# A change to a kernel

A Trainium2 kernel in raw Bass. Each change is traced through the code before it is run; then its result is given, and at the end why.

## The inputs

From the reference program:

~~~python
D_MODEL = 1024
BATCH = 1
SEQ = 256
DEPTH = 1
ATTN_HEAD_DIM = 64
ATTN_Q_HEADS = 16
ATTN_KV_HEADS = 2
ATTN_GROUP = ATTN_Q_HEADS // ATTN_KV_HEADS
ATTN_WIDTH = ATTN_Q_HEADS * ATTN_HEAD_DIM
ATTN_KV_WIDTH = ATTN_KV_HEADS * ATTN_HEAD_DIM
WINDOW = 128
ATTN_BLOCK = 128
HGRN_EXPAND = 128
HGRN_HEADS = D_MODEL // HGRN_EXPAND
HGRN_K = HGRN_EXPAND
HGRN_V = D_MODEL // HGRN_HEADS
HGRN_KEY_WIDTH = HGRN_HEADS * HGRN_K
HGRN_WIDTH = HGRN_HEADS * HGRN_V
CHUNK = 64
FFN_HIDDEN = -(-(8 * D_MODEL) // (3 * 256)) * 256
EPS = 1e-6
NEG_INF = -1e30
IN_SPLITS = (ATTN_WIDTH, ATTN_KV_WIDTH, ATTN_KV_WIDTH,
             HGRN_KEY_WIDTH, HGRN_KEY_WIDTH, HGRN_WIDTH, HGRN_WIDTH,
             D_MODEL, D_MODEL)
IN_WIDTH = sum(IN_SPLITS)
D_MIX = D_MODEL
SSD_WIDTH = D_MIX // 2
ATTN_WIDTH_2 = D_MIX - SSD_WIDTH
SSD_HEAD_DIM = 64
SSD_HEADS = SSD_WIDTH // SSD_HEAD_DIM
SSD_GROUPS = 2
SSD_HPG = SSD_HEADS // SSD_GROUPS
SSD_STATE = 128
SSD_CONV = 4
SSD_CHUNK = CHUNK
def setup_inputs(seed=0):
    out = dict(first_inputs(seed))
    for name, value in second_inputs(seed + 1).items():
        if name != "x":
            out[name + "_2"] = value
    return out
def setup_inputs(seed=0):
    import zlib
    import numpy as np
    out = dict(_drawn_inputs(seed))
    spreads = {}
    factors = {'b_in': 5.032,
     'attn_sinks': 8.0,
     'hgrn_lb_logits': 8.0,
     'hgrn_norm_g': 3.268,
     'norm_mix_w_2': 2.731,
     'ssd_conv_b_2': 8.0,
     'ssd_norm_w_2': 3.632,
     'norm_ffn_w_2': 3.052,
     'd_skip_2': 21.665}
    for name, (base, spread) in spreads.items():
        noise = np.random.default_rng([zlib.crc32(name.encode()), seed]).standard_normal(out[name].shape)
        drawn = base * np.exp(spread * noise) if base else spread * noise
        out[name] = __import__('jax').numpy.asarray(drawn.astype(out[name].dtype))
    for name, factor in factors.items():
        out[name] = (out[name] * factor).astype(out[name].dtype)
    return out
~~~

## The kernel

This version passes the check below. Parts that the changes do not touch are left out, as marked.

~~~python
from contextlib import ExitStack
import concourse.bass as bass
from concourse import mybir
F32 = mybir.dt.float32
F32R = mybir.dt.float32r
BF16 = mybir.dt.bfloat16
U32 = mybir.dt.uint32
ACT = mybir.ActivationFunctionType
ALU = mybir.AluOpType
AX_X = mybir.AxisListType.X
P = 128
D = 1024
KD = D // P
T = 256
TB = T // P
DH = 64
C = 64
FF = 2816
# ... lines 19 to 24 left out
W = 512
# ... lines 26 to 33 left out
def cm_tiles(bank=0):
    return [("cm", bank + m, m * P) for m in range(4)]
def tm_tiles(off, width, bank=2):
# ... lines 37 to 42 left out
for _i in range(2):
# ... lines 44 to 53 left out
NF = FF // 256
for _i in range(NF):
# ... lines 56 to 59 left out
GROUPS["v2"] = group("w_in_2", [(2568, W)], tm_tiles(0, W), "DD", "P1")
UNITS = [(1, 0, 0, 8, 1), (1, 0, 8, 8, 1), (1, 1, 0, 4, 2), (1, 1, 4, 4, 2), (1, 1, 8, 4, 2), (1, 1, 12, 4, 2),
         (2, 0, 0, 8, 1), (2, 1, 0, 4, 2), (2, 1, 4, 4, 2)]
# ... lines 63 to 73 stand in the diff
RES = {1: "out", 2: "down", 3: "oo", 4: "dd"}
# ... lines 75 to 81 stand in the diff
        parts = len(GROUPS[name]["parts"])
        for i in range(parts):
            tl.append(("panel", name, i))
            tl.extend(later)
            later.clear()
            if (name, i) in WITH_ADA:
                tl.append(("ada", next(ada)))
            if i == parts - 1:
                tl.append(("evac", name))
                if name.rstrip("0123456789") in ("f", "u", "xs", "bc", "hf"):
# ... lines 92 to 106 stand in the diff
    gemm("hq0", Y(2), X(3))
# ... lines 108 to 116 stand in the diff
    gemm("ba0", [("hA", 1)], [("hB", 1)])
    gemm("ba1", [("hC", 1)], [("hsplit", 0), ("hD", 1), ("hsplit", 1)])
    gemm("bh0")
# ... lines 120 to 136 stand in the diff
        gemm(f"u{i}")
    gemm("dd0")
    gemm("dd1", [], [], [("squares", 4)], [], [], [("norm", 4), ("store",)])
    assert next(ada, None) is None, "every panel of w_ada has its place"
    return tl
def build(nc, IN, out):
# ... lines 143 to 151 left out
    SIDX = {s: i for i, s in enumerate(stream)}
# ... lines 153 to 156 left out
    with ExitStack() as ctx:
        on = Signals()
        on.a_exp = ctx.enter_context(nc.semaphore("a_exp"))
        on.abc_psum = ctx.enter_context(nc.semaphore("abc_psum"))
        on.ada_done = ctx.enter_context(nc.semaphore("ada_done"))
        on.ada_psum = ctx.enter_context(nc.semaphore("ada_psum"))
        on.adt = ctx.enter_context(nc.semaphore("adt"))
        on.bm_psum = ctx.enter_context(nc.semaphore("bm_psum"))
        on.cb = ctx.enter_context(nc.semaphore("cb"))
        on.cb_psum = ctx.enter_context(nc.semaphore("cb_psum"))
        on.consts = ctx.enter_context(nc.semaphore("consts"))
        on.conv0 = ctx.enter_context(nc.semaphore("conv0"))
        on.conv_done = ctx.enter_context(nc.semaphore("conv_done"))
        on.dsink = ctx.enter_context(nc.semaphore("dsink"))
        on.dt_abs = ctx.enter_context(nc.semaphore("dt_abs"))
        on.dt_e = ctx.enter_context(nc.semaphore("dt_e"))
        on.dt_ln = ctx.enter_context(nc.semaphore("dt_ln"))
        on.dt_psum = ctx.enter_context(nc.semaphore("dt_psum"))
        on.dtw_hi = ctx.enter_context(nc.semaphore("dtw_hi"))
        on.dtw_lo = ctx.enter_context(nc.semaphore("dtw_lo"))
        on.dve_step = ctx.enter_context(nc.semaphore("dve_step"))
        on.esink = ctx.enter_context(nc.semaphore("esink"))
        on.evac_act = ctx.enter_context(nc.semaphore("evac_act"))
        on.evac_dve = ctx.enter_context(nc.semaphore("evac_dve"))
        on.ext_done = ctx.enter_context(nc.semaphore("ext_done"))
        on.ext_out = ctx.enter_context(nc.semaphore("ext_out"))
        on.g_done = ctx.enter_context(nc.semaphore("g_done"))
        on.hE1 = ctx.enter_context(nc.semaphore("hE1"))
        on.hE2 = ctx.enter_context(nc.semaphore("hE2"))
        on.hE3 = ctx.enter_context(nc.semaphore("hE3"))
        on.hE4 = ctx.enter_context(nc.semaphore("hE4"))
        on.hE5 = ctx.enter_context(nc.semaphore("hE5"))
        on.hKk = ctx.enter_context(nc.semaphore("hKk"))
        on.hKp = ctx.enter_context(nc.semaphore("hKp"))
        on.hQp = ctx.enter_context(nc.semaphore("hQp"))
        on.hQq = ctx.enter_context(nc.semaphore("hQq"))
        on.hS = ctx.enter_context(nc.semaphore("hS"))
        on.h_final = ctx.enter_context(nc.semaphore("h_final"))
        on.hat = ctx.enter_context(nc.semaphore("hat"))
        on.hat_psum = ctx.enter_context(nc.semaphore("hat_psum"))
        on.hb_done = ctx.enter_context(nc.semaphore("hb_done"))
        on.hdl = ctx.enter_context(nc.semaphore("hdl"))
        on.hdm = ctx.enter_context(nc.semaphore("hdm"))
        on.hf_log = ctx.enter_context(nc.semaphore("hf_log"))
        on.hfin = ctx.enter_context(nc.semaphore("hfin"))
        on.hk_done = ctx.enter_context(nc.semaphore("hk_done"))
        on.hkt = ctx.enter_context(nc.semaphore("hkt"))
        on.hkt_psum = ctx.enter_context(nc.semaphore("hkt_psum"))
        on.hkv_psum = ctx.enter_context(nc.semaphore("hkv_psum"))
        on.hq_done = ctx.enter_context(nc.semaphore("hq_done"))
        on.hs_done = ctx.enter_context(nc.semaphore("hs_done"))
        on.hsh = ctx.enter_context(nc.semaphore("hsh"))
        on.in_R2 = ctx.enter_context(nc.semaphore("in_R2"))
        on.in_brow = ctx.enter_context(nc.semaphore("in_brow"))
        on.in_dtw = ctx.enter_context(nc.semaphore("in_dtw"))
        on.in_par = ctx.enter_context(nc.semaphore("in_par"))
        on.in_rel = ctx.enter_context(nc.semaphore("in_rel"))
        on.in_x = [ctx.enter_context(nc.semaphore(f"in_x{b}")) for b in range(4)]
        on.kz = ctx.enter_context(nc.semaphore("kz"))
        on.kz_zero = ctx.enter_context(nc.semaphore("kz_zero"))
        on.lb_diff = ctx.enter_context(nc.semaphore("lb_diff"))
        on.lb_sig = ctx.enter_context(nc.semaphore("lb_sig"))
        on.c_silu = ctx.enter_context(nc.semaphore("c_silu"))
        on.merged = ctx.enter_context(nc.semaphore("merged"))
        on.mh = ctx.enter_context(nc.semaphore("mh"))
        on.mixed = ctx.enter_context(nc.semaphore("mixed"))
        on.negmax = ctx.enter_context(nc.semaphore("negmax"))
# ... lines 224 to 232 stand in the diff
        on.pool_step = ctx.enter_context(nc.semaphore("pool_step"))
        on.probs = ctx.enter_context(nc.semaphore("probs"))
        on.pt_done = ctx.enter_context(nc.semaphore("pt_done"))
        on.pt_psum = ctx.enter_context(nc.semaphore("pt_psum"))
        on.pv_done = ctx.enter_context(nc.semaphore("pv_done"))
        on.pv_psum = ctx.enter_context(nc.semaphore("pv_psum"))
        on.rt_done = ctx.enter_context(nc.semaphore("rt_done"))
        on.rd_done = ctx.enter_context(nc.semaphore("rd_done"))
        on.scores_done = ctx.enter_context(nc.semaphore("scores_done"))
        on.seg = ctx.enter_context(nc.semaphore("seg"))
        on.seg_exp = ctx.enter_context(nc.semaphore("seg_exp"))
        on.sig_part = ctx.enter_context(nc.semaphore("sig_part"))
        on.snh = ctx.enter_context(nc.semaphore("snh"))
        on.snorm_done = ctx.enter_context(nc.semaphore("snorm_done"))
        on.akz_zero = ctx.enter_context(nc.semaphore("akz_zero"))
        on.hat_zero = ctx.enter_context(nc.semaphore("hat_zero"))
        on.sq_done = ctx.enter_context(nc.semaphore("sq_done"))
        on.stored = ctx.enter_context(nc.semaphore("stored"))
        on.sy = ctx.enter_context(nc.semaphore("sy"))
        on.sy_psum = ctx.enter_context(nc.semaphore("sy_psum"))
        on.tile_done = ctx.enter_context(nc.semaphore("tile_done"))
        on.tmp_done = ctx.enter_context(nc.semaphore("tmp_done"))
        on.u_ready = ctx.enter_context(nc.semaphore("u_ready"))
# ... lines 256 to 278 left out
        on.mod_done = ctx.enter_context(nc.semaphore("mod_done"))
        on.pre_done = ctx.enter_context(nc.semaphore("pre_done"))
# ... lines 281 to 295 stand in the diff
        on.yz = ctx.enter_context(nc.semaphore("yz"))
# ... lines 297 to 300 left out
        TILE, USED, EV = {}, {}, {}
# ... lines 302 to 323 left out
        def sb(name, shape, dt=F32):
            return ctx.enter_context(nc.sbuf_tensor(name, shape, dt))
# ... lines 326 to 340 left out
        def scr(kb, *dims):
            n = 1
            for d in dims:
                n *= d
            v = arena[:, int((16 + kb) * 256):int((16 + kb) * 256) + n]
            if len(dims) == 1:
                return v
# ... lines 348 to 354 stand in the diff
        GA, GB = scr(22, KD, T), scr(30, KD, T)
        hQ, hK, hB, T1, T2 = scr(38, 4, T), scr(42, 4, T), scr(46, 4, T), scr(50, 4, T), scr(54, 4, T)
        hV, hG = scr(58, TB, 512), scr(62, 4, T)
# ... lines 358 to 360 left out
        sY, sZ, sT = scr(34, 4, T), scr(38, 4, T), scr(42, 4, T)
        q2, k2z, v2, R2 = scr(46, 4, T), scr(50, 8, T), scr(58, TB, 512), scr(62, 8, T)
# ... lines 363 to 368 left out
        ident, ones = sb("ident", [P, P]), sb("ones", [P, P])
        identb = sb("identb", [P, P], BF16)
        mask1, mask2 = sb("mask1", [P, 256], BF16), sb("mask2", [P, P], BF16)
        hmask = sb("hmask", [P, C], U32)
# ... lines 373 to 380 stand in the diff
        brow = sb("brow", [P, D])
        GATE = ((acc0[:], acc1[:]), (brow[:, 0:W], brow[:, W:D]))
        ACC = [acc0[:], acc1[:]] + [scr(28 + 2 * i, W) for i in range(8)] + [brow[:, 0:W], brow[:, W:D]]
        eps, negb = sb("eps", [P, 1]), sb("negb", [P, 8])
        lb, oml, lbd = (sb(n, [P, 8]) for n in ("lb", "oml", "lbd"))
        cact, mod = sb("cact", [P, 8]), sb("mod", [P, 48])
        am, af = sb("am", [P, 8]), sb("af", [P, 8])
        RM, NM, DS, ES, SU, RD = (sb(n, [P, 2, 8]) for n in ("RM", "NM", "DS", "ES", "SU", "RD"))
        E5 = sb("E5", [P, 4, 4])
        dtH, dtL = sb("dtH", [P, KD, 8], F32R), sb("dtL", [P, KD, 8], F32R)
        DT, DR, DA, DE, ADT = (sb(n, [P, TB, 8]) for n in ("DT", "DR", "DA", "DE", "ADT"))
# ... lines 392 to 399 stand in the diff
            return par[:, PAR[name][0] + i:PAR[name][0] + i + n]
        FIRST_USE = ("q0", "ba0", "bh0", "out0", "f0", "down0", "xs", "oo0", "u0", "dd0")
# ... lines 402 to 418 left out
        def un(k):
            return ps[:, 4 + k % 4, wide(k // 4)]
        def gain(n, k):
            return pc(("norm_mix_g", "norm_ffn_g")[n], k) if n < 2 else (am if n == 2 else af)[:, k:k + 1]
        def shift(n, k):
            o = (0 if n == 2 else 24) + k
            return mod[:, o:o + 1]
        def wide(c):
            return slice(c * T, (c + 1) * T)
# ... lines 428 to 490 left out
        def _(pool):
            steps = [0]
            def step(ins):
                steps[0] += 1
                ins.then_inc(on.pool_step, 1)
                pool.wait_ge(on.pool_step, steps[0])
# ... lines 497 to 500 left out
            step(pool.memset(eps[:], EPS))
            step(pool.memset(nega[:], 0.0))
# ... lines 503 to 514 stand in the diff
# ... lines 515 to 535 left out
# ... lines 536 to 541 stand in the diff
                    pool.wait_ge(on.hE3, e[1] + 1)
                    pool.wait_ge(on.hQp, e[1] + 1)
                    pool.tensor_tensor(hQ, hQ, T2, ALU.mult).then_inc(on.hQq, 1)
                elif e[0] == "hprep" and e[2] == 3:
                    if e[1]:
                        pool.wait_ge(on.o_psum, 2 * e[1])
                    else:
                        pool.wait_ge(on.kz, 4)
# ... lines 550 to 557 stand in the diff
                    pool.memset(k2z, 0.0).then_inc(on.kz_zero, 1)
        @block.scalar
        def _(act):
# ... lines 561 to 597 left out
            def norm(n):
# ... lines 599 to 608 left out
# ... lines 609 to 614 stand in the diff
                    for i in range(2):
                        nc.scalar.activation(GATE[g][i], ps[:, 2 * g + i, :], ACT.Copy).then_inc(on.gate_done, 1)
                for k in range(KD):
                    if n == 0 and k < 4:
                        first_hi(0, k, 1)
                    elif n == 0 and k in (4, 6):
# ... lines 621 to 632 stand in the diff
            def evac(name):
                g = name.rstrip("0123456789")
                i = int(name[len(g):] or 0)
                def each(dst, f, **kw):
                    for m, t in enumerate(GROUPS[name]["tiles"]):
                        if GROUPS[name]["evac"][m] == "A":
                            act.wait_ge(on.tile_done, TILE[name, m])
                            bias = {a: b(m) if callable(b) else b for a, b in kw.items()}
                            nc.scalar.activation(dst(m), ps[:, t[1], 0:T], f, **bias).then_inc(on.evac_act, 1)
# ... lines 642 to 723 left out
            for e in TL:
# ... lines 725 to 791 left out
                elif k == "hA":
                    s = e[1]
                    act.wait_ge(on.hkt_psum, s + 1)
                    for j in range(TB):
                        nc.scalar.activation(hKT[:, j], ps[:, 5 + j, :], ACT.Copy).then_inc(on.hkt, 1)
                elif k == "hC":
                    s = e[1]
                    for j in range(TB):
                        act.wait_ge(on.o_psum, 2 * s + j + 1)
                        v = ps[:, 4 + 3 * j, :].rearrange("p (h n) -> p h n", h=4)
                        nc.scalar.activation(T1[:, :, j * P:(j + 1) * P], v, ACT.Copy)
# ... lines 803 to 811 stand in the diff
                    act.wait_ge(*USED[PIDX["ba1", 1]])
                    nc.scalar.activation(pyH[:, 4 * s:4 * s + 4], YF0 if s == 0 else T1, ACT.Copy).then_inc(on.hsh, 1)
                elif k == "merge":
# ... lines 815 to 821 stand in the diff
                    nc.scalar.activation(DE[:], DE[:], ACT.Ln, bias=1.0).then_inc(on.dt_ln, 1)
# ... lines 823 to 835 stand in the diff
                        nc.scalar.activation(pyH[:, t], sY[:, t], ACT.Copy).then_inc(on.snh, 1)
                elif k == "store":
                    for j in range(TB):
                        act.wait_ge(on.rd_done, 8 + j + 1)
                        act.wait_ge(on.hg_done, j + 1)
                        nc.scalar.activation(OUT[:, j, half(0)], HG[:, j, half(0)], ACT.Copy,
                                             scale=R1[:, j:j + 1]).then_inc(on.out_left, 1)
        @block.vector
        def _(dve):
            v = nc.vector
            steps = [0]
            def step(ins):
                steps[0] += 1
                ins.then_inc(on.dve_step, 1)
                dve.wait_ge(on.dve_step, steps[0])
            def tt(o, a, b, op):
                return v.tensor_tensor(o, a, b, op)
            def stt(o, a, s, b, op0, op1):
                return v.scalar_tensor_tensor(out=o, in0=a, scalar=s, in1=b, op0=op0, op1=op1)
# ... lines 855 to 865 left out
            def before(n):
                if n == 2:
                    dve.wait_ge(on.ysq_done, 2)
                    step(stt(pre[:], XS[:, 0, :], EPS, YS[:, 0, :], ALU.mult, ALU.add))
                    v.tensor_scalar(pre[:], pre[:], 1.0 / D, EPS * EPS, ALU.mult, ALU.add).then_inc(on.pre_done, 1)
                else:
                    dve.wait_ge(on.sq_done, 4 * n + 2)
                    v.tensor_scalar(pre[:], XS[:, 0, :], 1.0 / D, EPS, ALU.mult, ALU.add).then_inc(on.pre_done, 1)
            def turn_over(n, j):
                if n == 2:
                    dve.wait_ge(on.ysq_done, 3 + j)
                    stt(S2[:, j:j + 1], XS[:, 1, j:j + 1], EPS, YS[:, 1, j:j + 1], ALU.mult,
# ... lines 878 to 912 stand in the diff
                    elif n == 0 and k in (4, 6):
# ... lines 914 to 930 stand in the diff
            def evac(name):
# ... lines 932 to 935 left out
                if name == "kv":
                    dve.wait_ge(on.evac_act, EV[name, 0][1])
# ... lines 938 to 1024 left out
            def tail(name):
# ... lines 1026 to 1031 left out
                elif g == "f":
                    dve.wait_ge(on.zh_done, i + 1)
                    tt(zL[:, 2 * i:2 * i + 2], ZT, zH[:, 2 * i:2 * i + 2].bitcast(F32), ALU.subtract).then_inc(on.z_ready, 1)
                elif g == "u":
                    dve.wait_ge(on.uconv_done, 8 * i + 8)
                    dve.wait_ge(on.u_silu, i + 1)
                    dve.wait_ge(on.z_ready, NF + i)
                    tt(ZT, UC[:, 0:2], UC[:, 2:4], ALU.mult).then_inc(on.zt_done, 1)
# ... lines 1040 to 1051 stand in the diff
                        split_lo(q)
                elif k == "norm":
# ... lines 1054 to 1073 left out
                elif k == "ada":
# ... lines 1075 to 1082 left out
                    for kk in range(KP):
# ... lines 1084 to 1086 left out
                        else:
                            ins = stt(to, raw[:, i % NRAW, kk], c, to, ALU.mult, ALU.add)
                        if kk < KP - 1:
# ... lines 1090 to 1100 stand in the diff
                    pu = u % 2
# ... lines 1102 to 1163 left out
                elif k == "hB":
# ... lines 1165 to 1170 left out
                    for c in (1, 2):
                        dve.wait_ge(on.hkv_psum, 3 * s + c + 1)
                        for h in range(4):
                            cs = slice(h * P, h * P + P)
                            ins = stt(hS[:, c, cs], hS[:, c - 1, cs], E5[:, h, c:c + 1], ps[:, bank[c], cs], ALU.mult,
                                      ALU.add)
                            ins.then_inc(on.hS, 1)
# ... lines 1178 to 1188 stand in the diff
                        if h < 3:
# ... lines 1190 to 1197 left out
                elif k == "merge":
                    for kk in range(4 * e[1], 4 * e[1] + 4):
                        dve.wait_ge(on.mh, kk + 1)
                        tt(p1L[:, kk], GA[:, kk], p1H[:, kk].bitcast(F32), ALU.subtract).then_inc(on.merged, 1)
                elif k == "h_final":
                    dve.wait_ge(on.rt_final, 1)
                    v.reciprocal(Rb[:], Ra[:]).then_inc(on.rd_final, 1)
                    dve.wait_ge(on.rd_final, 1)
# ... lines 1206 to 1211 stand in the diff
                    step(v.tensor_scalar(DR[:], DT[:], -1.0, None, ALU.mult))
# ... lines 1213 to 1248 left out
                elif k == "sY":
                    g = e[1]
                    dve.wait_ge(on.sy_psum, g + 1)
                    for t in range(2):
# ... lines 1253 to 1272 stand in the diff
                    low(3)
                if k == "norm" and e[1] == 2:
# ... lines 1275 to 1278 left out
        def _(pe):
            mm = nc.tensor.matmul
            def tr(o, i):
# ... lines 1282 to 1296 stand in the diff
                k0, nk = g["parts"][part]
# ... lines 1298 to 1300 left out
                if q > 1:
                    pe.wait_ge(on.w_lo, SIDX["w", q] + 1)
# ... lines 1303 to 1328 left out
                elif part == 0 and name in FIRST_USE:
# ... lines 1330 to 1332 left out
                    for k in range(nk):
                        pe.wait_ge(*operand_ready(name, k))
                        if q == 0:
# ... lines 1336 to 1343 stand in the diff
                            pe.wait_ge(*BANKFREE[name, m])
# ... lines 1345 to 1353 left out
            for e in TL:
                k = e[0]
                if k == "gate":
                    g = e[1]
                    pe.wait_ge(on.w_lo, SIDX["ada", (3, 23)[g]] + 1)
                    if g:
                        pe.wait_ge(*EV["oo0", 1])
# ... lines 1361 to 1363 left out
                elif k == "panel":
# ... lines 1365 to 1383 stand in the diff
                    if u:
# ... lines 1385 to 1387 left out
                    if kind == 1:
                        pe.wait_ge(on.consts, 1)
                        pe.wait_ge(*EV["q1", 3])
# ... lines 1391 to 1409 left out
                elif k == "pt":
# ... lines 1411 to 1415 left out
                    if u == NU1:
# ... lines 1417 to 1423 stand in the diff
                elif k == "pv":
# ... lines 1425 to 1427 left out
                    if kind == 1:
                        pe.wait_ge(*EV["kv", 2])
                    else:
                        pe.wait_ge(*EV["v2", 1])
# ... lines 1432 to 1494 left out
                        last.then_inc(on.o_psum, 1)
# ... lines 1496 to 1519 stand in the diff
                    pe.wait_ge(on.adt, 1)
# ... lines 1521 to 1559 left out
                elif k == "ysum":
                    pe.wait_ge(on.pv_done, 8)
# ... lines 1562 to 1576 stand in the diff
# ... lines 1577 to 1607 left out
~~~

## The check

Each version is built for the chip and then run in the instruction-level simulator with its race detector on. The run must end, and the outputs must be finite and agree with the reference within bounds. A version can fail by a data race, a semaphore race, a deadlock, NaN or inf, wrong values, a read of memory that it has not written, or a refusal by the build. The simulator fills memory that was never written with NaN and refuses most reads of bytes that still belong to an earlier tile.

## Change 1, to the kernel above

~~~diff
--- before.py
+++ after.py
@@ -63,11 +63,11 @@
 NU1 = 6
 WITH_ADA = [(_n, 0) for _n in ("ga0", "hq0", "hq1", "hf1")]
 WITH_ADA += [(f"f{_i}", 0) for _i in range(NF)]
-WITH_ADA += [("down0", _i) for _i in range(1, 6)]
-WITH_ADA += [("xs", 1), ("bc", 1), ("q2", 0), ("v2", 0)]
-ADA_COL = (4, 5, 0, 1, 2, 3, 6, 7, 8, 9, 10, 11)
-ADA_READ = {"down0": (2, 4), 2: (6, 4)}
-READS = list(ADA_READ)
+WITH_ADA += [("down0", _i) for _i in range(1, 6)] + [("down1", _i) for _i in range(4)]
+ADA_COL = (4, 5, 6, 7, 8, 9, 0, 1, 2, 3, 10, 11)
+SUM_AT = {"f2": (2, 1), "f4": (3, 1), "f6": (4, 1), "f8": (5, 1), "down0": (6, 1), "norm": (7, 3)}
+SUMS = list(SUM_AT)
+NSUM = 64
 GATE_OF = {1: 0, 3: 1}
 LATER = {("out1", 1): 1, ("down1", 5): 2, ("oo1", 1): 3}
 NORM_OF = {"q0": 0, "f0": 1, "xs": 2, "u0": 3}
@@ -75,7 +75,7 @@
 class Signals:
     pass
 def timeline():
-    tl = [("norm", 0), ("vectors",)]
+    tl = [("norm", 0)]
     ada = iter(range(24))
     later = []
     def gemm(name, *after):
@@ -92,15 +92,12 @@
                     later.append(("tail", name))
             if i < len(after):
                 tl.extend(after[i])
-    def sums(n):
-        q, count = ADA_READ[n]
-        return [("ada_sum", q + i, n) for i in range(count)]
     def X(u):
         return [("pv", u - 1)] * (u > 0) + [("scores", u)] * (u < NU1)
     def Y(u):
         return [("pt", u)] * (u < NU1) + [("yT", u - 1)] * (u > 0)
-    gemm("q0", [], [("setup",)])
-    gemm("q1")
+    gemm("q0")
+    gemm("q1", [("vectors",)], [("setup",)])
     gemm("kv", [], X(0))
     gemm("ga0", Y(0), X(1))
     gemm("ga1", Y(1), X(2))
@@ -108,9 +105,9 @@
     gemm("hf0", Y(3), X(4))
     gemm("hi0", Y(4), X(5) + [("hprep", 0, 0)])
     gemm("hg0", Y(5) + [("hprep", 0, 1)], X(6) + [("hprep", 0, 2)])
-    gemm("gb0", Y(6) + [("hprep", 0, 3)], [])
-    gemm("gb1", [("hA", 0)], [("hB", 0)])
-    gemm("hq1", [("hC", 0), ("hD", 0)])
+    gemm("gb0", Y(6) + [("hprep", 0, 3)], [("hA", 0)])
+    gemm("gb1", [("hB", 0)], [("hC", 0)])
+    gemm("hq1", [("hD", 0)])
     gemm("hf1")
     gemm("hi1", [("hprep", 1, 0), ("hprep", 1, 1)], [("hprep", 1, 2)])
     gemm("hg1", [("hprep", 1, 3)])
@@ -120,17 +117,16 @@
     gemm("bh1", [("merge", 0)], [("merge", 1)])
     gemm("out0")
     gemm("out1", [("squares", 1)], [("gate", 0), ("norm", 1)])
-    for i in range(NF - 1):
-        gemm(f"f{i}")
-    gemm(f"f{NF - 1}", [], sums("down0"))
-    gemm("down0", [("ada_read", "down0")])
-    gemm("down1", [], [], [("squares", 2)], [("mod", 0)], [], sums(2) + [("norm", 2)])
+    for i in range(NF):
+        gemm(f"f{i}", [("ada_sum", f"f{i}")] * (f"f{i}" in SUM_AT), [("ada_sum", "down0")] * (i == NF - 1))
+    gemm("down0")
+    gemm("down1", [], [], [("squares", 2)], [], [], [("norm", 2)])
     gemm("xs", [("h_final",)])
-    gemm("bc", [("dt",)])
+    gemm("bc", [("dt",)], [("dt_turn",)])
     gemm("q2", [], [("xdt",), ("sA", 0)])
     gemm("k2", [("sY", 0), ("sA", 1)], [("sY", 1), ("scores", 6)])
     gemm("v2", [("pt", 6)], [("pv", 6), ("scores", 7)])
-    gemm("z", [("pt", 7), ("yT", 6)], [("pv", 7), ("ysum",), ("snorm",), ("scores", 8)])
+    gemm("z", [("pt", 7), ("yT", 6)], [("pv", 7), ("yz",), ("scores", 8), ("ysum",), ("snorm",)])
     gemm("oo0", [("pt", 8), ("yT", 7), ("pv", 8), ("yT", 8)])
     gemm("oo1", [("squares", 3)], [("gate", 1), ("norm", 3)])
     for i in range(NF):
@@ -224,9 +220,7 @@
         on.o_bcast = ctx.enter_context(nc.semaphore("o_bcast"))
         on.o_psum = ctx.enter_context(nc.semaphore("o_psum"))
         on.o_rt = ctx.enter_context(nc.semaphore("o_rt"))
-        on.o_rd = ctx.enter_context(nc.semaphore("o_rd"))
         on.o_sq = ctx.enter_context(nc.semaphore("o_sq"))
-        on.oss_psum = ctx.enter_context(nc.semaphore("oss_psum"))
         on.out_left = ctx.enter_context(nc.semaphore("out_left"))
         on.out_right = ctx.enter_context(nc.semaphore("out_right"))
         on.panel_done = ctx.enter_context(nc.semaphore("panel_done"))
@@ -281,15 +275,15 @@
         on.s2_done = ctx.enter_context(nc.semaphore("s2_done"))
         on.ysq_done = ctx.enter_context(nc.semaphore("ysq_done"))
         on.y_done = ctx.enter_context(nc.semaphore("y_done"))
-        on.us0 = ctx.enter_context(nc.semaphore("us0"))
-        on.us1 = ctx.enter_context(nc.semaphore("us1"))
+        on.rb_copy = ctx.enter_context(nc.semaphore("rb_copy"))
+        on.rb_psum = ctx.enter_context(nc.semaphore("rb_psum"))
+        on.dt_raw = ctx.enter_context(nc.semaphore("dt_raw"))
+        on.dt_row = ctx.enter_context(nc.semaphore("dt_row"))
         on.ut_psum = ctx.enter_context(nc.semaphore("ut_psum"))
         on.yT_done = ctx.enter_context(nc.semaphore("yT_done"))
         on.yT_psum = ctx.enter_context(nc.semaphore("yT_psum"))
         on.yTh = ctx.enter_context(nc.semaphore("yTh"))
         on.yrt = ctx.enter_context(nc.semaphore("yrt"))
-        on.yrd = ctx.enter_context(nc.semaphore("yrd"))
-        on.ybcast = ctx.enter_context(nc.semaphore("ybcast"))
         on.ysq = ctx.enter_context(nc.semaphore("ysq"))
         on.yss = ctx.enter_context(nc.semaphore("yss"))
         on.ytmp = ctx.enter_context(nc.semaphore("ytmp"))
@@ -348,7 +342,7 @@
             names = "abc"[:len(dims)]
             return v.rearrange(f"p ({' '.join(names)}) -> p {' '.join(names)}", **dict(zip(names[1:], dims[1:])))
         vrow, dtw, ext = scr(10, P), scr(10.5, KD, 8), scr(40, 384)[0:8]
-        UN, Y, TMP = scr(44, TB, D), scr(52, TB, D), scr(36, KD, T)
+        Y, TMP = scr(52, TB, D), scr(44, KD, T)
         aQ, aK, aKZ, aV = scr(0, KD, T), scr(8, T), scr(66, 4, T), scr(9, TB, P)
         PR, PT, YT = scr(12, 8, P), scr(16, 8, P), scr(20, 512)
         hQp, hKp, hAT, hKT, hS = scr(0, 4, T), scr(4, 4, T), scr(8, 8, P), scr(12, TB, 512), scr(16, 3, 512)
@@ -373,8 +367,8 @@
         CL, M0, M1, SL, OL, J = (sb(n, [P, P]) for n in ("CL", "M0", "M1", "SL", "OL", "J"))
         UT = sb("UT", [P, P], BF16)
         reset = sb("reset", [P, T], BF16)
-        R0, R1, Ra, Rb, yR0, yR1, oR0, oR1 = (sb(n, [P, w]) for n, w in (
-            ("R0", TB), ("R1", TB), ("Ra", TB), ("Rb", TB), ("yR0", TB), ("yR1", TB), ("oR0", 8), ("oR1", 8)))
+        R0, R1, Ra, Rb = (sb(n, [P, TB]) for n in ("R0", "R1", "Ra", "Rb"))
+        dtrow = scr(58, T)[0:8]
         XS, YS, S2, pre = sb("XS", [P, 2, TB]), sb("YS", [P, 2, TB]), sb("S2", [P, TB]), sb("pre", [P, TB])
         fetch, fetch2 = sb("fetch", [P, 1]), sb("fetch2", [P, 1])
         acc0, acc1 = sb("acc0", [P, W]), sb("acc1", [P, W])
@@ -392,8 +386,11 @@
         nega, Bs = sb("nega", [P, 8]), sb("Bs", [P, 6, 8])
         ext_dram = nc.dram_tensor("ext_dram", (8, 384), F32).ap()
         ps = ctx.enter_context(nc.psum_tensor("ps", [P, 8, 512], F32))
-        yss, yrb = ps[:, 6:8, 0], ps[:, 7, 256:512]
-        adaps = {"down0": ps[:, 7, 0:16], 2: ps[:, 0, 0:16]}
+        ysum, rb = ps[:, 7, 0:T], ps[:, 7, T:2 * T]
+        rbs = scr(69, T)
+        def adaps(where, x):
+            b, c = (x // 2, x % 2 * 4 * NSUM) if where == "norm" else (7, 0)
+            return ps[:, b, c:c + 4 * NSUM]
         sc45 = ps[:, 4:6, :].rearrange("p b n -> p (b n)")
         pt67 = ps[:, 6:8, :].rearrange("p b n -> p (b n)")
         def pc(name, i=0, n=1):
@@ -503,12 +500,6 @@
             step(pool.memset(ident[:], 0.0))
             select(ident[:], (0, 1, -1), 1.0, ALU.not_equal)
             step(pool.memset(ones[:], 1.0))
-            def scale(n):
-                pool.wait_ge(on.rd_done, 2 * n + 1)
-                for c in range(4):
-                    pool.tensor_scalar(UN[:, 0, wide(c)], (Y if n == 2 else res)[:, 0, wide(c)], R1[:, 0:1], None,
-                                       ALU.mult).then_inc(on.us0, 1)
-            scale(0)
             step(pool.memset(identb[:], 0.0))
             select(identb[:], (0, 1, -1), 1.0, ALU.not_equal)
             step(pool.memset(mask1[:], 0.0))
@@ -536,6 +527,7 @@
             step(pool.tensor_copy(hmask[0:C, :], UT[0:C, 0:C]))
             step(pool.tensor_copy(hmask[C:P, :], UT[C:P, C:P]))
             pool.memset(fetch2[:], 0.0).then_inc(on.consts, 1)
+            pool.wait_ge(on.tmp_done, KD)
             pool.memset(aKZ, 0.0).then_inc(on.akz_zero, 1)
             for e in TL:
                 if e[0] == "hprep" and e[2] == 2:
@@ -550,8 +542,6 @@
                         pool.wait_ge(on.dtw_lo, 1)
                         pool.wait_ge(on.pv_psum, NU1)
                     pool.memset(hAT, 0.0).then_inc(on.hat_zero, 1)
-                elif e[0] == "norm" and 0 < e[1] < 4:
-                    scale(e[1])
                 elif e[0] == "h_final":
                     pool.wait_ge(on.u_ready, 24)
                     pool.wait_ge(on.h_final, 2)
@@ -609,6 +599,9 @@
                 if n == 2:
                     for j in range(TB):
                         root(n, j)
+                for j in range(TB):
+                    act.wait_ge(on.rb_psum, 2 * n + j + 1)
+                    nc.scalar.activation(rbs[:, j * P:(j + 1) * P], rb[:, j * P:(j + 1) * P], ACT.Copy).then_inc(on.rb_copy, 1)
                 if n in GATE_OF:
                     g = GATE_OF[n]
                     act.wait_ge(on.gate_psum, g + 1)
@@ -621,12 +614,12 @@
                         first_hi(1, k - 4, 2)
                     elif k == 4:
                         split_hi(AHEAD + next(PIDX[p] for p in LATER if LATER[p] == n))
+                    act.wait_ge(on.tmp_done, 8 * n + k + 1)
                     if n < 2:
-                        act.wait_ge(on.ut_psum, 4 * n + k // 2 + 1)
-                        nc.scalar.activation(p1H[:, k], un(k), ACT.Copy, scale=gain(n, k)).then_inc(on.uh_done, 1)
+                        nc.scalar.activation(p1H[:, k], TMP[:, k], ACT.Copy).then_inc(on.uh_done, 1)
                     else:
-                        act.wait_ge(on.tmp_done, 8 * (n - 2) + k + 1)
-                        nc.scalar.activation(p1H[:, k], TMP[:, k], ACT.Copy).then_inc(on.uh_done, 1)
+                        nc.scalar.activation(p1H[:, k], TMP[:, k], ACT.Identity,
+                                             bias=shift(n, k)).then_inc(on.uh_done, 1)
                 if n == 2:
                     act.wait_ge(on.sum_final, 1)
                     nc.scalar.activation(Ra[:], Ra[:], ACT.Sqrt, scale=1.0 / D, bias=eps[:, 0:1]).then_inc(on.rt_final, 1)
@@ -803,9 +796,10 @@
                         nc.scalar.activation(T2[:, :, j * P:(j + 1) * P], v, ACT.Square).then_inc(on.o_sq, 1)
                 elif k == "hD":
                     s = e[1]
-                    act.wait_ge(on.oss_psum, s + 1)
-                    nc.scalar.activation(oR0[:], ps[:, 5, 0:8], ACT.Sqrt, scale=1.0 / P,
-                                         bias=eps[:, 0:1]).then_inc(on.o_rt, 1)
+                    act.wait_ge(on.o_bcast, s + 1)
+                    for i in range(2):
+                        nc.scalar.activation(T2[:, 2 * i:2 * i + 2].rearrange("p h n -> p (h n)"), ps[:, 5 + i, :], ACT.Sqrt,
+                                             scale=1.0 / P, bias=eps[:, 0:1]).then_inc(on.o_rt, 1)
                 elif k == "hsplit":
                     s = e[1]
                     act.wait_ge(on.hfin, s + 1)
@@ -815,7 +809,7 @@
                     for kk in range(4 * e[1], 4 * e[1] + 4):
                         act.wait_ge(on.mixed, kk + 1)
                         nc.scalar.activation(p1H[:, kk], GA[:, kk], ACT.Copy).then_inc(on.mh, 1)
-                elif k == "dt":
+                elif k == "dt_turn":
                     act.wait_ge(on.dt_abs, 1)
                     nc.scalar.activation(DE[:], DA[:], ACT.Exp).then_inc(on.dt_e, 1)
                     act.wait_ge(on.dt_e, 1)
@@ -823,13 +817,14 @@
                 elif k == "sA":
                     act.wait_ge(on.seg, e[1] + 1)
                     nc.scalar.activation(SG, SG, ACT.Exp).then_inc(on.seg_exp, 1)
-                elif k == "ysum":
-                    nc.scalar.activation(fetch[:], eps[:], ACT.Sqrt)
+                elif k == "yz":
                     for t in range(4):
                         act.wait_ge(on.yz, t + 1)
                         nc.scalar.activation(sT[:, t], sY[:, t], ACT.Square).then_inc(on.ysq, 1)
+                elif k == "ysum":
+                    nc.scalar.activation(fetch[:], eps[:], ACT.Sqrt)
                     act.wait_ge(on.yss, 1)
-                    nc.scalar.activation(yR0[:], yss, ACT.Sqrt, scale=1.0 / 512, bias=eps[:, 0:1]).then_inc(on.yrt, 1)
+                    nc.scalar.activation(sT[:, 0], ysum, ACT.Sqrt, scale=1.0 / 512, bias=eps[:, 0:1]).then_inc(on.yrt, 1)
                 elif k == "snorm":
                     for t in range(4):
                         act.wait_ge(on.ytmp, t + 1)
@@ -878,35 +873,37 @@
                         ALU.add).then_inc(on.s2_done, 1)
                 dve.wait_ge(on.rt_done, 2 * n + j + 1)
                 v.reciprocal(R1[:, j:j + 1], R0[:, j:j + 1]).then_inc(on.rd_done, 1)
-            def read_ada(n):
-                a, count = ADA_READ[n]
-                dve.wait_ge(on.ada_psum, a - 2 + count)
-                c = 4 * ADA_COL[a]
-                tt(mod[:, c:c + 4 * count], adaps[n][:, 0:4 * count], pc("b_ada", c, 4 * count),
-                   ALU.add).then_inc(on.ada_done, 1)
+            def read_ada(where):
+                a, count = SUM_AT[where]
+                for x in range(count):
+                    c = 4 * ADA_COL[a + x]
+                    dve.wait_ge(on.ada_psum, a + x - 1)
+                    tt(mod[:, c:c + 4], adaps(where, x)[:, 0:4 * NSUM:NSUM], pc("b_ada", c, 4),
+                       ALU.add).then_inc(on.ada_done, 1)
             def norm(n):
                 if n == 0:
                     before(0)
                 if n in (0, 2):
                     turn_over(n, 0)
-                if n == 2:
-                    read_ada(2)
-                    dve.wait_ge(on.ada_done, 2)
-                    stt(af[:], mod[:, 32:40], 1.0, pc("norm_ffn_w_2", 0, 8), ALU.add, ALU.mult).then_inc(on.mod_done, 1)
                 turn_over(n, 1)
                 if n == 4:
                     return
-                dve.wait_ge(on.rd_done, 2 * n + 2)
-                for c in range(4):
-                    v.tensor_scalar(UN[:, 1, wide(c)], (Y if n == 2 else res)[:, 1, wide(c)], R1[:, 1:2], None,
-                                    ALU.mult).then_inc(on.us1, 1)
+                if n == 2:
+                    read_ada("norm")
+                    dve.wait_ge(on.ada_done, 8)
+                    stt(am[:], mod[:, 8:16], 1.0, pc("norm_mix_w_2", 0, 8), ALU.add, ALU.mult).then_inc(on.mod_done, 1)
+                    stt(af[:], mod[:, 32:40], 1.0, pc("norm_ffn_w_2", 0, 8), ALU.add, ALU.mult).then_inc(on.mod_done, 1)
+                    dve.wait_ge(on.mod_done, 1)
                 def low(k):
                     dve.wait_ge(on.uh_done, 8 * n + k + 1)
                     if n < 2:
-                        stt(p1L[:, k], un(k), gain(n, k), p1H[:, k].bitcast(F32), ALU.mult,
+                        tt(p1L[:, k], TMP[:, k], p1H[:, k].bitcast(F32), ALU.subtract).then_inc(on.u_ready, 1)
+                    else:
+                        stt(p1L[:, k], TMP[:, k], shift(n, k), p1H[:, k].bitcast(F32), ALU.add,
                             ALU.subtract).then_inc(on.u_ready, 1)
-                    else:
-                        tt(p1L[:, k], TMP[:, k], p1H[:, k].bitcast(F32), ALU.subtract).then_inc(on.u_ready, 1)
+                if n == 0:
+                    dve.wait_ge(on.in_par, 16)
+                dve.wait_ge(on.rb_copy, 2 * n + 2)
                 for k in range(KD):
                     if n == 0 and k < 4:
                         first_lo(0, k, 1, k == 3)
@@ -914,17 +911,12 @@
                         first_lo(1, k - 4, 2, k == 6)
                     elif k == 4:
                         split_lo(AHEAD + next(PIDX[p] for p in LATER if LATER[p] == n))
-                    if n >= 2:
-                        dve.wait_ge(on.ut_psum, 4 * n + k // 2 + 1)
-                        dve.wait_ge(on.mod_done, n - 1)
-                        v.tensor_scalar(TMP[:, k], un(k), gain(n, k), shift(n, k), ALU.mult,
-                                        ALU.add).then_inc(on.tmp_done, 1)
-                        if k:
-                            low(k - 1)
-                    else:
-                        low(k)
-                if n >= 2:
-                    low(KD - 1)
+                    if k == 7:
+                        dve.wait_ge(on.ut_psum, n + 1)
+                    stt(TMP[:, k], un(k), gain(n, k), rbs, ALU.mult, ALU.mult).then_inc(on.tmp_done, 1)
+                    if k:
+                        low(k - 1)
+                low(KD - 1)
                 if n == 2:
                     dve.wait_ge(on.sq_done, 12)
                     tt(Ra[:], XS[:, 0, :], XS[:, 1, :], ALU.add).then_inc(on.sum_final, 1)
@@ -1040,12 +1032,12 @@
                     dve.wait_ge(on.zt_done, i + 1)
                     dve.wait_ge(on.zh_done, NF + i + 1)
                     tt(zL[:, 2 * i:2 * i + 2], ZT, zH[:, 2 * i:2 * i + 2].bitcast(F32), ALU.subtract).then_inc(on.z_ready, 1)
-            dve.wait_ge(on.in_par, 16)
-            tt(lbd[:], pc("lb0", 0, 8), pc("lb1", 0, 8), ALU.subtract).then_inc(on.lb_diff, 1)
             for e in TL:
                 k = e[0]
                 if k == "squares":
                     before(e[1])
+                elif k == "vectors":
+                    tt(lbd[:], pc("lb0", 0, 8), pc("lb1", 0, 8), ALU.subtract).then_inc(on.lb_diff, 1)
                 elif k == "panel":
                     q = PIDX[e[1:]] + AHEAD
                     if q < len(panels) and e[1:] not in LATER:
@@ -1090,11 +1082,8 @@
                             step(ins)
                     ins.then_inc(on.w_lo, 1)
                     dve.wait_ge(on.w_lo, i + 1)
-                elif k == "ada_read":
+                elif k == "ada_sum":
                     read_ada(e[1])
-                elif k == "mod":
-                    dve.wait_ge(on.ada_done, 1)
-                    stt(am[:], mod[:, 8:16], 1.0, pc("norm_mix_w_2", 0, 8), ALU.add, ALU.mult).then_inc(on.mod_done, 1)
                 elif k == "scores":
                     u = e[1]
                     kind, n, h0, nh, nk = UNITS[u]
@@ -1178,11 +1167,10 @@
                         dve.wait_ge(on.hS, 9 * s + 4 * c + 1)
                 elif k == "hD":
                     s = e[1]
-                    dve.wait_ge(on.o_rt, s + 1)
-                    v.reciprocal(oR1[:], oR0[:]).then_inc(on.o_rd, 1)
-                    dve.wait_ge(on.o_bcast, s + 1)
-                    step(tt(T1.rearrange("p h n -> p (h n)").rearrange("p (b n) -> p b n", b=2),
-                            T1.rearrange("p h n -> p (h n)").rearrange("p (b n) -> p b n", b=2), ps[:, 5:7, :], ALU.mult))
+                    for i in range(2):
+                        dve.wait_ge(on.o_rt, 2 * s + i + 1)
+                        step(v.reciprocal(T2[:, 2 * i:2 * i + 2], T2[:, 2 * i:2 * i + 2]))
+                        step(tt(T1[:, 2 * i:2 * i + 2], T1[:, 2 * i:2 * i + 2], T2[:, 2 * i:2 * i + 2], ALU.mult))
                     for h in range(4):
                         ins = stt((YF0 if s == 0 else T1)[:, h], T1[:, h], pc("hgrn_norm_g", 4 * s + h), hG[:, h],
                                   ALU.mult, ALU.mult)
@@ -1206,6 +1194,9 @@
                     for j in range(TB):
                         v.tensor_scalar(res[:, j], Y[:, j], Rb[:, j:j + 1], None, ALU.mult).then_inc(on.h_final, 1)
                 elif k == "dt":
+                    dve.wait_ge(on.dt_raw, 1)
+                    v.tensor_copy(dtrow, ps[0:8, 7, 0:T]).then_inc(on.dt_row, 1)
+                elif k == "dt_turn":
                     dve.wait_ge(on.dt_psum, 1)
                     f = lambda n: pc(n, 0, 8).unsqueeze(1).broadcast_to([P, TB, 8])
                     step(tt(DT[:], ps[:, 7, 0:16].rearrange("p (j h) -> p j h", j=TB), f("dt_bias"), ALU.add))
@@ -1253,20 +1244,19 @@
                         stt(sY[:, 2 * g + t], XC[:, 2 * g + t], pc("d_skip", 2 * g + t),
                                  ps[:, 7, t * T:(t + 1) * T], ALU.mult, ALU.add).then_inc(on.sy, 1)
                         dve.wait_ge(on.sy, 2 * g + t + 1)
-                elif k == "ysum":
+                elif k == "yz":
                     for t in range(4):
                         dve.wait_ge(*EV["z", t])
                         tt(sY[:, t], sY[:, t], sZ[:, t], ALU.mult).then_inc(on.yz, 1)
-                    dve.wait_ge(on.yrt, 1)
-                    v.reciprocal(yR1[:], yR0[:]).then_inc(on.yrd, 1)
                 elif k == "snorm":
                     dve.wait_ge(on.yz, 4)
-                    dve.wait_ge(on.ybcast, 1)
+                    dve.wait_ge(on.yrt, 1)
+                    step(v.reciprocal(sT[:, 0], sT[:, 0]))
                     def low(t):
                         dve.wait_ge(on.snh, t + 1)
                         tt(pyL[:, t], sY[:, t], pyH[:, t].bitcast(F32), ALU.subtract).then_inc(on.snorm_done, 1)
                     for t in range(4):
-                        stt(sY[:, t], sY[:, t], pc("ssd_norm_w", t), yrb, ALU.mult, ALU.mult).then_inc(on.ytmp, 1)
+                        stt(sY[:, t], sY[:, t], pc("ssd_norm_w", t), sT[:, 0], ALU.mult, ALU.mult).then_inc(on.ytmp, 1)
                         if t >= 2:
                             low(t - 2)
                     low(2)
@@ -1282,15 +1272,30 @@
                 return nc.tensor.transpose(o, i, ident[:])
             def spread(o, column):
                 return mm(o, column.broadcast_to([P, P]), ident[:], start=True, stop=True)
-            def turn(n, c):
-                pe.wait_ge(on.us0, 4 * n + c + 1)
-                pe.wait_ge(on.us1, 4 * n + c + 1)
-                if c > 1:
-                    pe.wait_ge(on.u_ready, 8 * n + 2 * c - 2)
-                for k in (2 * c, 2 * c + 1):
-                    for j in range(TB):
-                        last = tr(un(k)[:, j * P:(j + 1) * P], UN[:, j, k * P:(k + 1) * P])
-                last.then_inc(on.ut_psum, 1)
+            def turn(n, ks, js):
+                for k in ks:
+                    for j in js:
+                        last = tr(un(k)[:, j * P:(j + 1) * P], (Y if n == 2 else res)[:, j, k * P:(k + 1) * P])
+                return last
+            def stream_in(n, i, j):
+                if n == 0:
+                    pe.wait_ge(on.in_x[2 * i + j], 16)
+                elif n == 2:
+                    pe.wait_ge(on.y_done, 2 * i + j + 1)
+                else:
+                    pe.wait_ge(*EV[f"{RES[n]}{i}", j])
+            def last_turn(n):
+                pe.wait_ge(on.tmp_done, 8 * n + 4)
+                turn(n, (7,), range(TB)).then_inc(on.ut_psum, 1)
+            def ada_sum(where):
+                a, count = SUM_AT[where]
+                pe.wait_ge(on.ada_done, a - 2)
+                for x in range(count):
+                    pe.wait_ge(on.w_lo, SIDX["ada", 2 * (a + x) + 1] + 1)
+                    for t in range(4):
+                        last = mm(adaps(where, x)[:, t * NSUM:(t + 1) * NSUM], ACC[a + x][:, t * P:(t + 1) * P],
+                                  ones[:, 0:NSUM], start=True, stop=True)
+                    last.then_inc(on.ada_psum, 1)
             def panel(name, part):
                 q = PIDX[name, part]
                 g = GROUPS[name]
@@ -1336,8 +1341,8 @@
                             pe.wait_ge(*((on.first_lo, k + 1) if k < 3 else (on.w_lo, 1)))
                         for t in g["tiles"]:
                             last = product(t, k)
-                        if name in NORM_OF and 0 < k < 3:
-                            turn(NORM_OF[name], k + 1)
+                    if name in NORM_OF:
+                        last_turn(NORM_OF[name])
                 else:
                     for m, t in enumerate(g["tiles"]):
                         if part == 0 and (name, m) in BANKFREE:
@@ -1365,19 +1370,27 @@
                     panel(e[1], e[2])
                 elif k == "norm":
                     n = e[1]
-                    if n < 4:
-                        turn(n, 0)
-                        turn(n, 1)
+                    if n == 4:
+                        continue
+                    for j in range(TB if n == 0 else 0):
+                        stream_in(0, 0, j)
+                        turn(0, range(4), (j,))
+                    if n:
+                        stream_in(n, 0, 0)
+                        stream_in(n, 0, 1)
+                        turn(n, range(4), range(TB))
+                    if n == 2:
+                        ada_sum("norm")
+                    for j in range(TB):
+                        stream_in(n, 1, j)
+                        turn(n, (4, 5, 6), (j,))
+                    for j in range(TB):
+                        pe.wait_ge(on.rd_done, 2 * n + j + 1)
+                        if j:
+                            pe.wait_ge(on.rb_copy, 2 * n + 1)
+                        spread(rb[:, j * P:(j + 1) * P], R1[:, j:j + 1]).then_inc(on.rb_psum, 1)
                 elif k == "ada_sum":
-                    q, n = e[1:]
-                    pe.wait_ge(on.w_lo, SIDX["ada", 2 * q + 1] + 1)
-                    if n == 2:
-                        pe.wait_ge(on.ada_done, 1)
-                    for t in range(4):
-                        o = 4 * (q - ADA_READ[n][0]) + t
-                        last = mm(adaps[n][:, o:o + 1], ACC[q][:, t * P:(t + 1) * P], ones[:, 0:1], start=True,
-                                  stop=True)
-                    last.then_inc(on.ada_psum, 1)
+                    ada_sum(e[1])
                 elif k == "scores":
                     u = e[1]
                     kind, n, h0, nh, nk = UNITS[u]
@@ -1417,7 +1430,7 @@
                         pe.wait_ge(on.sy, 4)
                         pe.wait_ge(on.cb, 2)
                     if u == len(UNITS) - 1:
-                        pe.wait_ge(on.ytmp, 4)
+                        pe.wait_ge(on.yrt, 1)
                     for b in range(8):
                         last = tr(pt67[:, b * P:(b + 1) * P], PR[:, b, :])
                     last.then_inc(on.pt_psum, 1)
@@ -1496,24 +1509,22 @@
                 elif k == "hD":
                     s = e[1]
                     pe.wait_ge(on.o_sq, 2 * s + 2)
-                    for h in range(4):
-                        for j in range(TB):
-                            last = mm(ps[:, 5, 2 * h + j:2 * h + j + 1], T2[:, h, j * P:(j + 1) * P], ones[:, 0:1],
-                                      start=True, stop=True)
-                    last.then_inc(on.oss_psum, 1)
-                    pe.wait_ge(on.o_rd, s + 1)
-                    for x in range(8):
-                        last = spread(ps[:, 5 + x // 4, (x % 4) * P:(x % 4 + 1) * P], oR1[:, x:x + 1])
+                    for i in range(2):
+                        last = mm(ps[:, 5 + i, :], ones[:], T2[:, 2 * i:2 * i + 2].rearrange("p h n -> p (h n)"),
+                                  start=True, stop=True)
                     last.then_inc(on.o_bcast, 1)
                 elif k == "dt":
                     pe.wait_ge(on.dtw_lo, 1)
-                    for j in range(TB):
-                        for kk in range(KD):
-                            pe.wait_ge(on.u_ready, 16 + kk + 1)
-                            js = slice(j * P, (j + 1) * P)
-                            for x, (wt, at_) in enumerate(((dtH, p1H), (dtH, p1L), (dtL, p1H))):
-                                last = mm(ps[:, 7, j * 8:(j + 1) * 8], at_[:, kk, js], wt[:, kk, :],
-                                          start=kk == 0 and x == 0, stop=kk == KD - 1 and x == 2)
+                    pe.wait_ge(on.u_ready, 24)
+                    for kk in range(KD):
+                        for x, (wt, at_) in enumerate(((dtH, p1H), (dtH, p1L), (dtL, p1H))):
+                            last = mm(ps[0:8, 7, 0:T], wt[:, kk, :], at_[:, kk, :], start=kk == 0 and x == 0,
+                                      stop=kk == KD - 1 and x == 2)
+                    last.then_inc(on.dt_raw, 1)
+                elif k == "dt_turn":
+                    pe.wait_ge(on.dt_row, 1)
+                    for j in range(TB):
+                        last = nc.tensor.transpose(ps[:, 7, 8 * j:8 * j + 8], dtrow[:, j * P:(j + 1) * P], ident[0:8, 0:8])
                     last.then_inc(on.dt_psum, 1)
                 elif k == "xdt":
                     pe.wait_ge(on.xc_done, 1)
@@ -1562,15 +1573,8 @@
                     pe.wait_ge(on.pt_done, 8)
                     for t in range(4):
                         pe.wait_ge(on.ysq, t + 1)
-                        for j in range(TB):
-                            last = mm(yss[:, j:j + 1], sT[:, t, j * P:(j + 1) * P], ones[:, 0:1], start=t == 0,
-                                      stop=t == 3)
+                        last = mm(ysum, ones[:], sT[:, t], start=t == 0, stop=t == 3)
                     last.then_inc(on.yss, 1)
-                elif k == "snorm":
-                    pe.wait_ge(on.yrd, 1)
-                    for j in range(TB):
-                        last = spread(yrb[:, j * P:(j + 1) * P], yR1[:, j:j + 1])
-                    last.then_inc(on.ybcast, 1)
 INPUTS = ["x", "w_in", "b_in", "w_branch_attn", "w_branch_hgrn", "w_out", "w_ffn_gate", "w_ffn_up", "w_ffn_down",
           "w_ada_2", "w_in_2", "w_out_2", "w_up_2", "w_down_2"]
 def kernel(**inputs):
~~~

### Trace

1. Hunks in order.
- Constants: ADA_COL permuted, SUM_AT replaces ADA_READ, NSUM = 64, WITH_ADA moved.
- timeline: "vectors", "setup", hA to hC, ada_sum and ysum moved; dt_turn and yz added; `sums`, ada_read and mod removed.
- Semaphores: us0, us1, o_rd, oss_psum, yrd, ybcast removed; rb_copy, rb_psum, dt_raw, dt_row added.
- Buffers: UN removed, TMP to scr(44), dtrow at scr(58), rbs at scr(69), rb in bank 7 columns 256–511, adaps in banks 7, 0, 1.
- Pool: `scale` removed; aKZ memset waits on tmp_done.
- ACT: copies rb to rbs; p1H comes from TMP for every n; hD, dt_turn, yz, ysum rewritten.
- DVE: read_ada, norm, hD, dt, snorm rewritten.
- PE: turn reads res or Y; last_turn, ada_sum, rb spread, hD, dt, ysum rewritten.

2. Ada count. WITH_ADA gives 4 + 11 + 5 + 4 = 24, matching `range(24)`. Indices 2..9 map to column blocks 6,7,8,9,0,1,2,3. Blocks 0–3 and 6–9 cover both shifts and scales, while indices 0, 1, 10 and 11 are gate blocks. The mapping is consistent.

3. Does last_turn deadlock? DVE waits `on.ut_psum, n + 1` only at k = 7. last_turn needs tmp_done 8n+4, which DVE reaches at k = 3. The first panel holds four k values: 22 FF blocks make six down panels, and KD = 8 makes two. Its last operand needs low(3), executed in iteration k = 4, before the k = 7 wait. No cycle arises.

4. Bank 7 inside a norm. un(3) is columns 0–255; un(7) and rb are columns 256–511. Spread j = 1 waits on `on.rb_copy, 2 * n + 1`; DVE starts after `on.rb_copy, 2 * n + 2`; last_turn overwrites rb after four tmp_done. PE, ACT and DVE take turns there.

5. Arena. TMP is 44–52 KiB and Y is 52–60, so they abut. ACC[2..9] is 28–44, clear of TMP. rbs at 69–70 lies inside aKZ (66–70) and R2 (62–70). `pool.wait_ge(on.tmp_done, KD)` orders norm 0's eight reads of rbs before the aKZ memset. The lines issuing the R2 load are left out, so its order against norm 2 cannot be judged.

6. Removed waits at norm 0. Old `turn` waited on us0, incremented by Pool's `scale(0)`, which stood after `step(pool.memset(ident[:], 0.0))`, the select that finishes ident, and the ones memset. Thus us0 also carried "ident is written" to PE. The new sequence is:
`pe.wait_ge(on.in_x[2 * i + j], 16)`
`turn(0, range(4), (j,))`
with `tr` passing `ident[:]` as an operand.

7. Does another line order ident before that read? in_x counts the arrival of x. Pool's step increments pool_step, and no printed PE line waits on it. The consts wait occurs only in scores, and consts is incremented after all masks. rd_done, waited before spread, comes later than the first transposes and derives from x through ACT and DVE. ("norm", 0) is the first timeline entry. The left-out lines before `for e in TL` cannot be inspected, but the printed lines that enforced this order are gone. The Trainium skill's overview says engines run their own streams in parallel and meet only through semaphores. On the printed code, Pool's writes of ident and PE's first transposes are therefore unordered.

8. The tail ada sums at norm 2. `adaps` gives x = 0 bank 0 columns 0–255, x = 1 bank 0 columns 256–511, and x = 2 bank 1. After f2, f4, f6, f8 and down0, ada_psum = 5 and ada_done = 5. PE waits once, `pe.wait_ge(on.ada_done, a - 2)` = 5, then runs all three x. After x = 0, ada_psum = 6, and PE begins x = 1 after at most a w_lo wait.

9. DVE's read for x = 0 waits `on.ada_psum, a + x - 1` = 6, then reads bank 0. Nothing makes it wait for 7, and nothing makes PE's x = 1 wait for ada_done 6. PE may write bank 0 while DVE reads it, on all quadrants. The PSUM page of the Trainium skill says such an overlap in one bank and quadrant is a collision even at different columns. The old code read only after the whole group, with `a - 2 + count`. DVE's preceding turn_over may delay the read past the writes, but orders nothing. This is a second unordered access, possible by timing.

10. Single sums. f2, f4, f6, f8 and down0 have count 1. Each next ada_sum waits for the previous ada_done, so bank 7 is ordered among them.

11. hD. Two matmuls with ones sum T2 over partitions into banks 5 and 6. ACT overwrites T2 after o_bcast, and DVE reciprocates each half after o_rt. N = 512 fp32 fits one bank. Closed by `act.wait_ge(on.o_bcast, s + 1)`.

12. dt. A [8, 256] product in bank 7 is copied to dtrow; dt_row precedes the transposes into the same bank, and dt_psum precedes DVE's read. Y's SBUF bytes under dtrow were last read by DVE for h_final, which its own later `conv_done` waits cover, by ACT's Square before ysq_done, and by PE transposes that ended before ut_psum. Shapes are legal: [8, 128] with ident[0:8, 0:8].

13. snorm. yrt follows yss; the reciprocal on sT[:, 0] is stepped before use, and PE has finished reading sT by yss. The rewritten chain is ordered.

14. Weighing. The earliest fault is PE's read of ident at norm 0, left without its us0 ordering; it does not depend on data, only on no unseen wait standing in front. The second is bank 0 at norm 2, where DVE's read of x = 0 and PE's write of x = 1 are unordered in printed lines. Both are races, the first met at the start. The numerics and counts look sound, so a data race is forecast.

Verdict before the run: it fails with a data race (chance of passing: 12 in 100).

### Result

The version failed with a data race.

~~~text
PsumBankConflict: PSUM bank conflict (core 0): DVE READ(ps) and the earlier PE WRITE(ps) both use PSUM bank 0, partitions 0-31, and nothing orders them: the earlier instruction is PE instruction #3486 and engine DVE is only synchronized with PE instructions through #3482.
Prior Instruction I-7411 :  PE Matmult out=[dt.float32@ps_set+448:[[4096, 128], [1, 64]]] in=[dt.float32@ones_set:[[128, 128], [1, 64]], dt.float32@arena_set+14720:[[22016, 128], [1, 128]]] start_tensor_calc=True stop_tensor_calc=True tile_size=(128, 128) tile_position=(0, 0)  update:S[ada_psum]++1
Current Instruction I-2783 : DVE TensorTensor wait:S[ada_psum]>=6 out=[dt.float32@mod_set+4:[[48, 128], [1, 4]]] in=[dt.float32@ps_set:[[4096, 128], [64, 4]], dt.float32@par_set+118:[[382, 128], [1, 4]]] op=AluOpType.add  update:S[ada_done]++1
~~~

## Trying a fix

Steps 8 and 9 found it: DVE's TensorTensor, released at ada_psum>=6, reads PSUM bank 0 while PE #3486 writes columns 448–511, block x = 1. DVE knows PE only through #3482. DVE must wait for the whole group, ada_psum 8; single sums keep their count.

~~~diff
--- before.py
+++ after.py
@@ -878,5 +878,5 @@
                 for x in range(count):
                     c = 4 * ADA_COL[a + x]
-                    dve.wait_ge(on.ada_psum, a + x - 1)
+                    dve.wait_ge(on.ada_psum, a + count - 2)
                     tt(mod[:, c:c + 4], adaps(where, x)[:, 0:4 * NSUM:NSUM], pc("b_ada", c, 4),
                        ALU.add).then_inc(on.ada_done, 1)
~~~

For "norm", 7 + 3 - 2 = 8 follows every write to banks 0 and 1; for a count of 1 the value stays a - 1. PE needs no DVE read inside the group, and DVE already waited for 8 at x = 2, so no new deadlock arises. The remaining risk is a later fault hidden by this one, likeliest the unseen R2 load against rbs at norm 2. A pass is favoured. Chance of passing: 77 in 100.

The patched version passed the check.

The run passes, so the wait for 8 satisfies the check; no chip ran the patched version. It cures the race. The x = 0 and x = 1 reads need only 7, so their overlap with the bank 1 matmuls is given up. A PE wait on `ada_done` between x = 0 and x = 1 would also do. "follows every write to banks 0 and 1" holds for this group's matmuls only; the R2 worry rested on left-out lines.

## Why change 1 failed

The deciding rule is on the PSUM page of the Trainium skill: two engines must be kept apart by bank and quadrant, not by address, so disjoint columns of one bank do not help. Before the change, `dve.wait_ge(on.ada_psum, a - 2 + count)` held DVE until the whole group was summed. A chip would be harmed whenever the two accesses overlap in time: `PSUM_COLLISION`, status 1004 and mostly wrong data for the reader.

The trace in hindsight. The lead cause was wrong; the real one stood second, in steps 8 and 9, with the right values.

Step 7, "therefore unordered", concerns PE's first transposes, which read `ident`. The patched version keeps the lines that the step quotes, and it ran clean under the race detector. An ordering therefore exists there, likely in left-out lines, which the step admitted it could not inspect.

Step 14, "The earliest fault is PE's read of ident", fails with it: the check reported the bank 0 pair at norm 2.

Step 5 left the R2 load open on left-out lines; the patched version's run shows no race there.

To carry over. When a group wait is split into one wait per item, check whether a later item's matmul writes the same PSUM bank and quadrant as the item being read, even at other columns, and whether a wait on either engine orders the two. When a removed wait seems to leave an operand unordered but setup lines are left out, do not rank that above a race whose both sides are printed.
